# A change to a kernel

A Trainium2 kernel in Tile. Each change is traced through the code before it is run; then its result is given, and at the end why.

## The inputs

From the reference program:

~~~python
D_MODEL = 2048
BATCH = 1
SEQ = 256
DEPTH = 2
DEC_BATCH = 8
DEC_SEQ = 4
PAST_LEN = 2048
PAGE_SIZE = 128
S5_WIDTH = D_MODEL // 2
CONV_WIDTH = D_MODEL - S5_WIDTH
S5_GROUP_CH = 16
S5_GROUPS = S5_WIDTH // S5_GROUP_CH
S5_STATE = 64
IN_COLS = S5_WIDTH + 2 * CONV_WIDTH
CONV_K = 31
D_FF = (11 * D_MODEL) // 4
FFN_K = 3
PE_DIM = 256
LN_EPS = 1e-5
DT_MIN = 1e-3
DT_MAX = 1e-1
ALPHA = (2.0 * DEPTH) ** 0.25
BETA = (8.0 * DEPTH) ** -0.25
kernel_name = "hymba_s5_conformer_convffn_deepnorm_step"
~~~

The reference program's inputs, by name, type and shape:

~~~text
x_prompt: float32 [1, 256, 2048]
x_sample: float32 [8, 4, 2048]
state_s5_re: float32 [2, 8, 64, 64]
state_s5_im: float32 [2, 8, 64, 64]
cache_conv: float32 [2, 8, 30, 1024]
cache_ffn_conv: float32 [2, 8, 2, 11264]
p_prompt: float32 [2, 1, 256, 256]
p_sample: float32 [2, 8, 4, 256]
w_in: float32 [2, 2048, 3072]
s5_lam_re: float32 [2, 64, 64]
s5_lam_im: float32 [2, 64, 64]
s5_log_dt: float32 [2, 64]
s5_b_re: float32 [2, 64, 64, 16]
s5_b_im: float32 [2, 64, 64, 16]
s5_c_re: float32 [2, 64, 16, 64]
s5_c_im: float32 [2, 64, 16, 64]
s5_d: float32 [2, 64, 16]
s5_w_glu: float32 [2, 1024, 1024]
conv_w: float32 [2, 31, 1024]
conv_b: float32 [2, 1024]
conv_ln_g: float32 [2, 1024]
conv_ln_b: float32 [2, 1024]
w_out: float32 [2, 2048, 2048]
ln1_g: float32 [2, 2048]
ln1_b: float32 [2, 2048]
ffn_w_up: float32 [2, 2048, 11264]
ffn_conv_w: float32 [2, 3, 11264]
ffn_conv_b: float32 [2, 11264]
ffn_w_down: float32 [2, 5632, 2048]
ln2_g: float32 [2, 2048]
ln2_b: float32 [2, 2048]
pe_w: float32 [2, 256, 2048]
pe_w_gate: float32 [2, 2048, 2048]
ln3_g: float32 [2, 2048]
ln3_b: float32 [2, 2048]
~~~

## The kernel

This version passes the check below. Parts that the changes do not touch are left out, as marked.

~~~python
from contextlib import ExitStack
import concourse.bass as bass
import concourse.tile as tile
from concourse import mybir
from concourse.masks import make_identity
F32 = mybir.dt.float32
F32R = mybir.dt.float32r
I32 = mybir.dt.int32
AF = mybir.ActivationFunctionType
OP = mybir.AluOpType
P = 128
DM = 2048
KD = DM // P
SEQ = 256
NB = 8
NT = 4
TOK = SEQ + NB * NT
DEPTH = 2
# ... lines 19 to 23 left out
CVC = 8
# ... lines 25 to 30 left out
CW = 30 + SEQ + 1
CS = CK - 1 + NT + 1
CBW = CW + NB * CS
STW = CBW - 3
EW = 2 + SEQ + NB * 6
TG = TOK // 3
STEP = 4
NCH = TOK // STEP
UB = 8
SB = 8
SPLIT_AHEAD = 2
RAW_BUFS = 4
SUB_BUFS = 5
LO_BUFS = 4
RATE = (1.05, 0.9)
SETUP_RATE = 3
BANK = 1400.0
TICK = 2
U_LAG = 8000.0
BACK_LAG = 7000.0
LOAD_LAG = 8000.0
PS_LAG = 1500.0
PJ_LAG = 6000.0
Q_LAG = 3000.0
W1 = 8
MEAN = 4
B_LAG = 6000.0
M0_LAG = 8000.0
# ... lines 59 to 64 stand in the diff
NATIVE = 10
G_CUT = (32, 40, 64, 64)
U_AT = {1: [4], 2: [5], 3: [6], 4: [7]}
PRM = {}
_o = 0
for _n, _w in (("ln1_g", 16), ("ln1_b", 16), ("ln2_g", 16), ("ln2_b", 16),
               ("conv_b", 8), ("conv_ln_g", 8), ("conv_ln_b", 8), ("s5_d", 8),
               ("ffn_conv_w0", 88), ("ffn_conv_w1", 88), ("ffn_conv_w2", 88), ("ffn_conv_b", 88)):
    PRM[_n] = _o
    _o += _w
NPRM = _o
NMIX = PRM["ffn_conv_w0"]
EPARTS = ((0, 1), (2, 3, 4, 5), (6, 7), (8, 9), (10, 11, 12, 13), (14, 15))
def _order(mat, ms, ks, g):
    ms, ks = list(ms), list(ks)
    out = [(mat, k, m) for k in ks for m in ms[:g]]
    for m in ms[g:]:
        out += [(mat, k, m) for k in ks]
    return out
def layer_phases():
    ph = [("u0", _order("w_in", range(4), range(KD), 4))]
    for j in range(CVC):
        ph.append((f"p{j}", _order("w_in", [8 + j, 16 + j], range(KD), 0)))
        if j in U_AT:
            ph.append((f"v{j}", _order("w_in", U_AT[j], range(KD), 0)))
    ph.append(("g", _order("s5_w_glu", range(8), range(8), 4)))
    ph.append(("o", _order("w_out", range(KD), range(KD), 5)))
    for z, ms in enumerate(EPARTS[:3]):
        ph.append((f"e{z}", _order("pe_w", ms, range(PEK), 0)))
    j0 = 0
    for h, n in enumerate(FH):
        ms = [m for j in range(j0, j0 + n) for m in (j, FF + j)]
        ph.append((f"up{h}", _order("ffn_w_up", ms, range(KD), 5 if h == 0 else 0)))
# ... lines 98 to 101 left out
        ph.append((f"dn{h}", dn))
        j0 += n
    for z, ms in enumerate(EPARTS[3:]):
        ph.append((f"e{3 + z}", _order("pe_w", ms, range(PEK), 0)))
    ph.append(("pg", _order("pe_w_gate", range(KD), range(KD), 5)))
    return ph
PHASES = layer_phases()
NBLK = sum(len(b) for _, b in PHASES)
NUNIT = NBLK // UB
assert NUNIT * UB == NBLK
class Meter:
    def __init__(self, core, eng):
        self.core, self.eng = core, eng
    def __getattr__(self, name):
        f = getattr(self.eng, name)
        def call(out, *args, **kw):
# ... lines 118 to 122 left out
            self.core.dve_c = max(self.core.dve_c, self.core.pe_t) + cost
# ... lines 124 to 129 left out
        return self.t[ix[1]]
class Core:
    def __init__(self, tc, a, ctx):
        self.tc, self.nc, self.a, self.ctx = tc, tc.nc, a, ctx
        self.V = Meter(self, tc.nc.vector)
        self.pe_t = self.pe_l = self.dve_t = self.dve_c = 0.0
        self.freed = []
        self.scan = None
        self.rate = SETUP_RATE
        self.bg = []
        self.late, self.timed = [], []
        self.evq, self.ev_pos, self.acc_n = [], 0, 0
        self.lz, self.lz_n = None, 0
        self.pos = 0
        self.next_dma = 0
        self.next_hi = 0
        self.next_lo = 0
        self.raw = {}
# ... lines 148 to 153 stand in the diff
            u = self.next_dma
            t = self.wp.tile([P, UB * P], F32, tag="wraw", name="wraw", bufs=RAW_BUFS)
            self.nc.sync.dma_start(t, self.a["wts"][u])
            self.raw[u] = t
            self.next_dma += 1
    def stream_hi(self, upto):
        upto = min(upto, self.nblk // SB - 1)
        while self.next_hi <= upto:
            s = self.next_hi
            if s < NATIVE:
                self.stream_dma(s)
                self.sub[s] = [self.raw.pop(s)]
                self.next_hi += 1
                self.stream_dma(s + RAW_BUFS - 1)
                continue
            self.stream_dma(s + 1)
            hi = self.wp.tile([P, SB * P], F32R, tag="whi", name="whi", bufs=SUB_BUFS)
            self.nc.scalar.activation(hi, self.raw[s], AF.Copy)
            self.sub[s] = [hi]
            self.next_hi += 1
    def stream_lo(self, upto):
        upto = min(upto, self.nblk // SB - 1)
        while self.next_lo <= upto:
# ... lines 177 to 182 left out
            self.V.tensor_tensor(lo, self.raw.pop(s), self.sub[s][0].bitcast(F32), OP.subtract)
            self.sub[s].append(lo)
            self.next_lo += 1
            self.freed.append((s + RAW_BUFS, self.dve_c + FREE_LAG))
    def next_block(self):
        s, o = divmod(self.pos, SB)
        if o == 0:
# ... lines 190 to 193 left out
            self.sub.pop(s - 1, None)
        if o % TICK == 0:
            if s < NATIVE:
                self.need(2 * s + o // 4)
            self.tick()
        self.pos += 1
        return [w[:, o * P:(o + 1) * P] for w in self.sub[s]]
    def start(self, gen, rate):
        b = [gen, rate, 0.0]
        self.bg.append(b)
        return b
    def defer(self, n, fn):
        self.late.append([n, fn])
    def at(self, ns, fn):
        self.timed.append((self.pe_t + ns, fn))
    def run_timed(self, force=False):
        for x in list(self.timed):
# ... lines 211 to 216 stand in the diff
    def tick(self):
        for x in self.late:
            x[0] -= 1
        while self.late and self.late[0][0] <= 0:
            self.late.pop(0)[1]()
        while self.freed and self.freed[0][1] <= self.pe_t:
            self.stream_dma(self.freed.pop(0)[0])
        self.run_timed()
        if self.scan:
            self.scan[2] = min(self.scan[2] + self.rate * (self.pe_t - self.pe_l), BANK)
            while self.scan and self.scan[2] > 0 and self.step(self.scan):
                pass
        self.pe_l = self.pe_t
        for b in list(self.bg):
            if b is self.scan:
                continue
            b[2] = min(b[2] + b[1], 2 * b[1])
            while b[2] > 0 and self.step(b):
                pass
    def step(self, b):
        t = self.dve_t
        try:
            cost = next(b[0])
        except StopIteration:
            if b in self.bg:
                self.bg.remove(b)
            if b is self.scan:
                self.scan = None
            return False
        if cost is None:
            return False
        b[2] -= self.dve_t - t if b is self.scan else cost
        return True
    def finish(self, b):
        while b in self.bg:
            self.step(b)
            self.run_timed(True)
    def among(self, gens):
        while gens:
# ... lines 256 to 276 left out
    def need(self, k):
        while self.lz is not None and self.lz_n <= k + LOOK:
# ... lines 279 to 283 left out
    def acc_tile(self):
        while self.evq and self.evq[0][0] <= self.acc_n - 5:
            self.evict()
        self.acc_n += 1
        return self.ps.tile([P, 512], F32, tag="acc", name="acc", bufs=5)
    def evict(self):
        self.evq.pop(0)[1]()
# ... lines 291 to 296 left out
    def run(self, blocks, xs, evac, sums=None, wide=False):
# ... lines 298 to 300 left out
        for _, k, m in blocks:
# ... lines 302 to 306 left out
            if m not in accs:
                if wide and len(accs) == 4:
                    accs[m] = (1 << 30, self.ps.tile([P, 512], F32, tag="one", name="acc5", bufs=1))
                else:
                    t = self.acc_tile()
                    accs[m] = (self.acc_n, t)
            out = accs[m][1][:, :TOK]
            n = seen[m]
            first, last = n == 0, n == tot[m] - 1
            if len(w) == 1:
                self.pe_t += 485.0
                nc.tensor.matmul(out, w[0], self.x32[k], start=first, stop=last)
            else:
                xh, xl = xs(k)
                self.pe_t += 400.0
                nc.tensor.matmul(out, w[0], xh, start=first, stop=False)
                if k == k0 and not last and (pend or not seen[m]):
                    nc.tensor.matmul(out, w[1], xh, start=False, stop=False)
                    pend.append((out, w[0], xl))
                else:
                    nc.tensor.matmul(out, w[0], xl, start=False, stop=False)
                    nc.tensor.matmul(out, w[1], xh, start=False, stop=last)
            seen[m] += 1
            if last:
                a, t = accs.pop(m)
# ... lines 332 to 337 stand in the diff
        for b in range(4):
            c = slice(32 * b, 32 * b + 32)
            self.nc.tensor.matmul(out[c], w[:, c], x, start=start, stop=stop, tile_position=(0, 32 * b))
    def ln_begin(self, n):
        return {"n": n, "i": 0}
    def ln_tile(self, tag, bufs=1):
        return self.lp.tile([P, TOK], F32, tag=tag, name=tag, bufs=bufs)
    def ln_banks(self, st, n):
        if st["n"] != DM:
            return [self.acc_tile() for _ in range(n)]
        t = self.ps.tile([P, 2, 512], F32, tag="two", name="lnp", bufs=1)
        return [t[:, i] for i in range(n)]
    def ln_acc(self, st, v, last=False):
        nc = self.nc
        i = st["i"]
        st["i"] += 1
        if i == 0:
            def mean():
                cps = self.ln_banks(st, 1)[0]
                nc.tensor.matmul(cps[:, :TOK], self.ones_d, v, start=True, stop=True)
                st["c"], st["s1"], st["s2"] = self.ln_tile("ln_c"), self.ln_tile("ln_s1"), self.ln_tile("ln_s2")
                nc.scalar.activation(st["c"], cps[:, :TOK], AF.Copy, scale=float(DM) / P)
                st["v0"] = v
            def first():
                self.V.tensor_tensor(v, v, st["c"], OP.subtract)
                nc.scalar.activation(st["s2"], v, AF.Square)
            self.defer(st.get("mean", 2) if st["n"] == DM else MEAN, mean)
            self.defer(2, first)
            return
        def shift():
            if not (last and st.get("pre")):
                self.V.tensor_tensor(v, v, st["c"], OP.subtract)
            st["q"] = self.ln_tile("ln_q", 1)
            nc.scalar.activation(st["q"], v, AF.Square)
        def add():
            if last:
                st["tail"] = (v, st["q"])
                return
            self.V.tensor_tensor(st["s1"], st["v0"] if i == 1 else st["s1"], v, OP.add)
            self.V.tensor_tensor(st["s2"], st["s2"], st["q"], OP.add)
        self.defer(1, shift)
        self.defer(2, add)
    def ln_pre(self, st, v, scale=1.0):
# ... lines 381 to 384 left out
    def ln_finish(self, st, fill=None, keep=False, subs=()):
# ... lines 386 to 393 left out
        st["md"], st["r"] = b1[:, :TOK], b0[:, 8:8 + TOK]
# ... lines 395 to 400 left out
        nc.tensor.matmul(b1[:, :TOK], full, st["s1"], start=True, stop=False)
        fill(0)
        stats(1, 0, tail[0])
        nc.tensor.matmul(b1[:, :TOK], full, tail[0], start=False, stop=True)
# ... lines 405 to 409 left out
        def sub(n=1):
            while subs and n:
                subs.pop(0)()
# ... lines 413 to 446 left out
        nc.tensor.matmul(b0[:, 8:8 + TOK], self.ones_d[:TG], dg.rearrange("p z t -> p (z t)"),
# ... lines 448 to 474 left out
    def prm(self, name, i):
        if name in ("ln3_g", "ln3_b"):
            return self.ln3[:, self.layer, int(name == "ln3_b"), i:i + 1]
        o = PRM[name] + i
        if o >= NMIX:
            return self.parf[:, o - NMIX:o - NMIX + 1]
        return self.par[:, o:o + 1]
    def ln_layer(self, st, which, fill=None):
        nc = self.nc
        early = 2 if which == 3 else 2
        self.ln_finish(st, fill, subs=[lambda m=m: self.ln_sub(st, self.x32[m]) for m in range(early)])
        gb = [(self.prm(f"ln{which}_g", m), self.prm(f"ln{which}_b", m)) for m in range(KD)]
        def norm(m):
            t = self.ln_scale(st, self.x32[m])
            g, b = gb[m]
            nc.scalar.activation(self.xh[m], t, AF.Identity, bias=b, scale=g)
            nc.scalar.activation(self.x32[m], t, AF.Identity, bias=b, scale=g)
# ... lines 492 to 497 left out
    def setup(self, mp):
        nc, a = self.nc, self.a
        C = DEPTH * NPAIR
        V = self.V
        room = [(self.stack_tile(mp).rearrange("p s w -> p (s w)"), 4 * STW // C)]
        room += [(self.sm[n].rearrange("p q i m -> p (q i m)"), k) for n, k in (("e", 16), ("o", 13))]
        used = [0]
        def tl(w=C):
            k = -(-w // C)
            while used[0] + k > room[0][1]:
                room.pop(0)
# ... lines 509 to 511 left out
            return room[0][0][:, o:o + w]
# ... lines 513 to 516 left out
        def exp_parts(x, y, n, r, acc, si):
# ... lines 518 to 522 left out
            V.tensor_scalar(acc, r, 1.0 / 40320.0, None, op0=OP.mult)
            for f in (5040.0, 720.0, 120.0, 24.0, 6.0, 2.0, 1.0):
                V.scalar_tensor_tensor(acc, acc, 1.0 / f, r, op0=OP.add, op1=OP.mult)
            V.tensor_scalar(si.bitcast(I32), n, 127.0, 8388608.0, op0=OP.add, op1=OP.mult)
            return acc, si
# ... lines 528 to 618 left out
        self.pe_t += 1700.0
# ... lines 620 to 624 left out
    def wait(self, ns):
        t = self.pe_t + ns
        for _ in range(40):
            if self.pe_t >= t:
                return
            yield None
    def until(self, t):
        yield from self.wait(t - self.pe_t)
    def big_tile(self):
        return self.pp.tile([P, 4 * STW], F32R, tag="big", name="big", bufs=1)
    def stack_tile(self, mp, j=0):
        if j % 2:
            return self.big_tile().bitcast(F32).rearrange("p (s w) -> p s w", s=4)
        return mp.tile([P, 4, STW], F32, tag="stack", name="stack", bufs=1)
# ... lines 639 to 665 left out
    def s5_out(self, l, c, cc, bc, pw, bs, work):
# ... lines 667 to 670 left out
        cb = cc.rearrange("p q i o -> p q (i o)").rearrange("p q (k w) -> p q k w", k=1).to_broadcast(shp)
        ap = [self.aP[:, i, :, sl].rearrange("p k q -> p q k").rearrange("p q (k o) -> p q k o", o=1)
              .to_broadcast(shp) for i in range(2)]
        V.tensor_tensor(m1, cb, ap[0], OP.mult)
        V.tensor_tensor(m2, cb, ap[1], OP.mult)
        yield 1.0
        V.tensor_tensor(pw[:, :, 0, 1:5], m1[:, :, :, :CIN], m2[:, :, :, CIN:], OP.subtract)
        V.scalar_tensor_tensor(pw[:, :, 1, 1:5], m1[:, :, :, CIN:], -1.0, m2[:, :, :, :CIN],
                               op0=OP.mult, op1=OP.subtract)
        nc.scalar.activation(pw[:, :, 0, 0], cc[:, :, 0], AF.Copy)
        nc.scalar.activation(pw[:, :, 1, 0], cc[:, :, 1], AF.Copy, scale=-1.0)
        yield 1.0
        shp = [P, 4, 2 * CIN]
        s1, s2 = work(shp), work(shp)
        bb = bc.rearrange("p q i o -> p q (i o)")
        qq = [self.q[:, i, sl].rearrange("p (q o) -> p q o", o=1).to_broadcast(shp) for i in range(2)]
        V.tensor_tensor(s1, bb, qq[0], OP.mult)
        V.tensor_tensor(s2, bb, qq[1], OP.mult)
        for g in range(2):
            h = slice(g * ST, (g + 1) * ST)
            V.tensor_tensor(bs[h, :, 0, g], s1[h, :, :CIN], s2[h, :, CIN:], OP.subtract)
            V.tensor_tensor(bs[h, :, 1, g], s1[h, :, CIN:], s2[h, :, :CIN], OP.add)
        yield 1.0
    def s5_steps(self, bs, pw, kp):
# ... lines 695 to 700 stand in the diff
                                 pw[:, q, i, 0:4].rearrange("p k o -> p (k o)"), start=(i == 0), stop=(i == 1),
                                 tile_position=(0, 32 * q))
        kv = kps[:, :4 * CIN].rearrange("p (k o) -> p k o", o=CIN)
        for g in range(2):
            nc.scalar.activation(kp[:, 3:7, g], kv, AF.Copy, scale=self.mask2[:, g:g + 1])
    def s5_early(self, l, pool):
        nc, V, eng = self.nc, self.V, self.nc.sync
        def once(n, shp):
            return pool.tile(shp, F32, name=n, tag=n, bufs=1)
        pw, bs, kp = once("pw", [P, 4, 2, 5, CIN]), once("bsm", [P, 4, 2, 2, CIN]), once("kp", [P, 7, 2, CIN])
        sd = once("s5de", [P, S5C])
        o = PRM["s5_d"]
        eng.dma_start(sd, self.a["prm"][l][:, o:o + S5C])
        nc.gpsimd.memset(bs, 0.0)
        nc.gpsimd.memset(kp[:, 0:3], 0.0)
        def work(shp):
            n = 1
# ... lines 718 to 746 left out
    def s5(self, l, mp):
# ... lines 748 to 768 left out
        def work(shp):
            while finals:
                finals.pop(0)()
# ... lines 772 to 809 left out
        def load_u(c):
            us = mp.tile([P, 4, NCH], F32, name="ust", tag="ust", bufs=2)
            d = self.u_d[c][0].rearrange("(q c) s n -> c q s n", q=4)
            for s in range(4):
                nc.sync.dma_start(us[32 * s:32 * s + 32], d[:, :, s])
            return us
        def make_e(c, bt, qb=None):
            m = bt
            if not early:
                m = work([P, 4, 2, ST])
                yield from self.s5_into(m, bt, qb)
            mf = m.rearrange("p q i s -> p (q i) s")
            ef = em.rearrange("p q i m -> p (q i) m")
            for g in range(2):
                nc.scalar.activation(ef[:, :, g * ST:(g + 1) * ST], mf, AF.Copy, scale=self.mask2[:, g:g + 1])
        def make_o(c, cc, bc=None):
            if early:
                pk = cc
# ... lines 828 to 834 stand in the diff
                self.at(PS_LAG + 500.0, lambda: state.update(k=False))
                yield None
                k0 = kp[:, 3].rearrange("p g o -> p (g o)")
                V.scalar_tensor_tensor(k0, self.eye, self.prm("s5_d", c), k0, op0=OP.mult, op1=OP.add)
                kd = self.dp.tile([P, 7 * 2 * CIN], F32, tag="k_d", name="k_d", bufs=2)
                G.dma_start(kd, kp.rearrange("p k g o -> p (k g o)"))
                pk = pw[:, :, :, 1:5]
            while state["p"] < c - 1:
                yield None
            of = om.rearrange("p q i (r g o) -> p (q i) r g o", g=2, o=CIN)
            pf = pk.rearrange("p q i k o -> p (q i) k o")
            for g in range(2):
                h = slice(g * ST, (g + 1) * ST)
                nc.scalar.activation(of[h, :, :, g], pf[h], AF.Copy)
            if early:
                self.at(PS_LAG, lambda: state.update(o=c))
                return
            def back():
                load_t(c, kd)
                self.at(LOAD_LAG, lambda: state.update(o=c))
            self.at(BACK_LAG, back)
        def tables(c):
            tb = mp.tile([P, 2, N4], I32, tag="stb", name="stb", bufs=1)
            shp = [P, 4, NCH]
            f = self.fint[:, cols(c)].rearrange("p (q o) -> p q o", o=1).to_broadcast(shp)
            n = self.tix.rearrange("p (o n) -> p o n", o=1).to_broadcast(shp)
            tv = tb.rearrange("p k (q n) -> p k q n", n=NCH)
            G.tensor_tensor(tv[:, 1], n, f, OP.mult)
            G.tensor_tensor(tb[:, 0], tb[:, 1], self.quart.to_broadcast([P, N4]), OP.add)
            m = self.mag[:, cols(c)].rearrange("p (q o) -> p q o", o=1).to_broadcast(shp)
            k = self.keep.rearrange("p (o n) -> p o n", o=1).to_broadcast(shp)
            for i in range(2):
                G.tensor_tensor(d0[:, i], k, m, OP.mult)
            f = tb.bitcast(F32)
            self.at(2500.0, lambda: nc.scalar.activation(f, tb, AF.Sin, scale=6.283185307179586 / 4294967296.0))
            return f
# ... lines 871 to 876 stand in the diff
            return v
        def scan(c, v, tb):
            shp = [P, 2, N4]
            cosb, sinb = [tb[:, k:k + 1].to_broadcast(shp) for k in range(2)]
            A, B = work(shp), work(shp)
            V.tensor_tensor(A, v[:, :, :N4], cosb, OP.mult)
            V.tensor_tensor(B, v[:, :, :N4], sinb, OP.mult)
            yield 1.0
            V.tensor_tensor(A[:, 0], A[:, 0], B[:, 1], OP.add)
            V.tensor_tensor(A[:, 1], A[:, 1], B[:, 0], OP.subtract)
            yield 1.0
            Af = A.rearrange("p r t -> p (r t)")
            V.tensor_tensor_scan(Af, d0.rearrange("p r q n -> p (r q n)"), Af, 0.0, OP.mult, OP.add)
            yield 1.0
            V.tensor_tensor(B, A, cosb, OP.mult)
            yield 1.0
            V.tensor_tensor(A, A, sinb, OP.mult)
            yield 1.0
            Av, Bv = [t.rearrange("p r (q n) -> p r q n", n=NCH) for t in (A, B)]
            e = SEQ // STEP
            while state["p"] < c - 1:
                yield None
            for i in range(2):
                G.tensor_copy(H[:, i, :, e:], h0[:, 4 * c:4 * c + 4, i])
            V.tensor_tensor(H[:, 0, :, 1:e], Bv[:, 0, :, 0:e - 1], Av[:, 1, :, 0:e - 1], OP.subtract)
            V.tensor_tensor(H[:, 1, :, 1:e], Av[:, 0, :, 0:e - 1], Bv[:, 1, :, 0:e - 1], OP.add)
            yield 1.0
            def final():
                f = fin[:, 4 * c:4 * c + 4]
                G.tensor_tensor(f[:, :, 0, 0:1], Bv[:, 0, :, e - 1:e], Av[:, 1, :, e - 1:e], OP.subtract)
                G.tensor_tensor(f[:, :, 1, 0:1], Av[:, 0, :, e - 1:e], Bv[:, 1, :, e - 1:e], OP.add)
                for i in range(2):
                    G.tensor_tensor(f[:, :, i, 1:], f[:, :, i, 1:], Bv[:, i, :, e:], OP.add)
            finals.append(final)
# ... lines 911 to 916 stand in the diff
                self.strips(o, om[:, q, 0], H[:, 0, q], False, False)
                self.strips(o, om[:, q, 1], H[:, 1, q], False, True)
            return y
        def gelu(c, y):
            y5 = mp.tile([P, N4], F32, tag="y5", name="y5", bufs=1)
            w = mp.tile([P, N4], F32, tag="yw", name="yw", bufs=1)
            nc.scalar.activation(w, y[:, :N4], AF.Square)
            nc.scalar.activation(y5, y[:, :N4], AF.Copy)
            self.at(PS_LAG + 1000.0, lambda: state.update(y=False))
            nc.scalar.activation(w, w, AF.Identity, bias=1.0, scale=0.044715)
            yield from self.wait(1500.0)
            V.tensor_tensor(w, w, y5, OP.mult)
            nc.scalar.activation(w, w, AF.Tanh, scale=0.7978845608028654)
            yield from self.wait(1000.0)
            V.scalar_tensor_tensor(w, w, 1.0, y5, op0=OP.add, op1=OP.mult)
            d = self.dp.tile([P, 4, NCH], F32, tag="y_d", name="y_d", bufs=2)
            G.dma_start(d, w.rearrange("p (q n) -> p q n", n=NCH))
            dv = d.rearrange("(r c) q n -> c r q n", r=4)
            u = self.u32[c].rearrange("p (r n) -> p r n", r=4)
            def back():
                for q in range(4):
                    nc.sync.dma_start(u[32 * q:32 * q + 32], dv[:, :, q])
                self.gdone.append((c, self.pe_t + LOAD_LAG))
# ... lines 940 to 942 left out
        state = {"i": -1, "p": -1, "e": -1, "o": -1, "y": False, "k": False}
        finals = []
        def prep():
            if l == 0:
                yield from self.wait(Q_LAG)
            while l and not self.u_d:
# ... lines 949 to 952 left out
            for c in range(S5C):
                while state["i"] < c - 1:
                    yield None
                yield from make_e(c, *ge)
                state["e"] = c
                if c + 1 < S5C:
                    self.at(B_LAG, lambda: nxt.append(load_e(c + 1, nc.sync)))
                yield from make_o(c, *go)
                if c + 1 < S5C:
                    go = load_o(c + 1, nc.sync)
                    while not nxt:
                        yield None
                    ge = nxt.pop()
                    yield from self.wait(3000.0)
            self.rate = RATE[l]
        def main():
            if l == 0:
                yield from self.wait(M0_LAG)
            G.memset(om, 0.0)
# ... lines 972 to 978 stand in the diff
                state["i"] = c
                yield from self.wait(PS_LAG)
                yield from scan(c, v, tb)
                if c + 1 < S5C:
                    tb = tables(c + 1)
                streams.insert(0, tail(c, us.pop(c)))
        def loads():
            for c in range(S5C):
                while c not in self.u_d or state["p"] < c - 2:
                    yield None
                yield from self.until(self.u_d[c][1])
                us[c] = load_u(c)
                self.at(LOAD_LAG, lambda c=c: ready.add(c))
        def tail(c, us):
# ... lines 993 to 999 stand in the diff
            state["p"] = c
            yield from self.wait(PS_LAG)
            yield from gelu(c, y)
        nxt = []
        go0 = load_o(0, nc.gpsimd)
        bt0 = None if early else self.s5_load(l, 0, mp, nc.gpsimd, "b")
        if l:
            G.tensor_copy(kp[:, 0, 0, 0:1], self.x32[0][:, 0:1])
        G.memset(bs, 0.0)
        G.memset(kp[:, 0:3], 0.0)
        G.memset(H[:, :, :, 0:1], 0.0)
        if l == 0:
            self.rate = SETUP_RATE
            yield from self.setup(mp)
        us, ready = {}, set()
        streams = [loads(), prep(), main()]
        yield from self.among(streams)
        nc.gpsimd.dma_start(a["fin"][l], fin)
    def mixer(self, l, ph):
        nc, a = self.nc, self.a
        V = self.V
        with self.tc.tile_pool(name="mx", bufs=1) as mp:
            self.u32 = [mp.tile([P, TOK], F32, name=f"u32_{c}", tag=f"u32_{c}") for c in range(S5C)]
            cvo = [mp.tile([P, TOK], F32, name=f"cvo_{c}", tag=f"cvo_{c}") for c in range(CVC)]
            self.u_d, self.gdone = {}, []
            scan = self.scan = self.start(self.s5(l, mp), 0.0)
            def ev_u(m, acc):
                t = self.u32[m].rearrange("p (s n) -> p s n", s=STEP)
                nc.scalar.activation(t, acc.rearrange("p (n s) -> p s n", s=STEP), AF.Copy)
                d = self.dp.tile([P, STEP, NCH], F32, tag=f"u_d{m}", name=f"u_d{m}", bufs=1)
                nc.gpsimd.dma_start(d, t)
                self.u_d[m] = (d, self.pe_t + U_LAG)
            self.run(ph["u0"], self.xs, ev_u)
            cst = self.ln_begin(CVC * P)
            stacks, cbuf, cws = {}, {}, {}
            def taps(j):
                cws[j] = mp.tile([P, 4, 8, 32], F32, tag="cw", name="cw", bufs=1)
                nc.gpsimd.dma_start(cws[j], a["convw"][l, j])
            def stack(j):
                cb, d = cbuf.pop(j)
                out = self.stack_tile(mp, j)
                def back(eng):
                    for s in range(4):
                        eng.dma_start(out[32 * s:32 * s + 32], d[:, s:s + STW].rearrange("(b c) w -> c b w", b=4))
                back(nc.gpsimd if j < CVC - 1 else nc.sync)
                nc.gpsimd.dma_start(a["convo"][l, j], d)
                stacks[j] = out
            def window(t, b, off):
                w = t[:, b, off:off + (NB - 1) * CS + NT]
                return bass.AP(tensor=w.tensor, offset=w.offset, ap=[list(w.ap[0]), [CS, NB], [1, NT]])
            gsplit = set()
            def split_g(force=False, n=S5C):
                while n and self.gdone and (force or self.gdone[0][1] <= self.pe_t):
                    c = self.gdone.pop(0)[0]
# ... lines 1054 to 1082 stand in the diff
                        part["v"] = t
                        return
                    nc.scalar.activation(t, acc, AF.Tanh, scale=0.5)
                    v = part["v"]
                    def glu():
                        V.scalar_tensor_tensor(cb[:, 30:30 + SEQ], t[:, :SEQ], 1.0, v[:, :SEQ],
                                               op0=OP.add, op1=OP.mult)
                        new = cb[:, CW:].rearrange("p (b t) -> p b t", t=CS)[:, :, CK - 1:CK - 1 + NT]
                        V.scalar_tensor_tensor(new, t[:, SEQ:].rearrange("p (b t) -> p b t", t=NT), 1.0,
                                               v[:, SEQ:].rearrange("p (b t) -> p b t", t=NT),
                                               op0=OP.add, op1=OP.mult)
                        nc.gpsimd.dma_start(d, cb)
# ... lines 1095 to 1107 stand in the diff
                split_g()
                while k not in gsplit:
                    self.step(scan)
                    self.run_timed(True)
                    split_g(True)
                return self.xh[8 + k], self.xl[8 + k]
            def ev_g(m, acc):
                t = mp.tile([P, TOK], F32, tag="cvt", name="gt", bufs=3)
                nc.scalar.activation(t, acc, AF.Tanh, scale=0.25)
                w = mp.tile([P, TOK], F32, tag="cvt", name="gt", bufs=3)
                V.scalar_tensor_tensor(w.rearrange("p (n s) -> p s n", s=STEP),
                                       t.rearrange("p (s n) -> p s n", s=STEP), 1.0,
                                       self.u32[m].rearrange("p (s n) -> p s n", s=STEP), op0=OP.add, op1=OP.mult)
# ... lines 1121 to 1131 stand in the diff
            self.flush()
            self.ln_finish(cst, lambda z: z and fill(z), keep=True)
            th = {}
            def c_norm(j):
                t = self.ln_scale(cst, cvo[j])
                nc.scalar.activation(cvo[j], t, AF.Identity, bias=self.prm("conv_ln_b", j),
                                     scale=self.prm("conv_ln_g", j))
                nc.scalar.activation(t, cvo[j], AF.Tanh, scale=0.5)
                th[j] = t
            def c_silu(j):
                V.scalar_tensor_tensor(cvo[j], th.pop(j), 1.0, cvo[j], op0=OP.add, op1=OP.mult)
                self.split_hi(8 + j, cvo[j], 0.5)
            self.lazy(self.pipeline(CVC, ((0, lambda j: self.ln_sub(cst, cvo[j])), (1, c_norm), (2, c_silu),
                                          (3, lambda j: self.split_lo(8 + j, cvo[j], 0.5)))))
            if G_CUT[2] < G_CUT[3]:
                fill(2)
            self.load_p(l, mp)
            st = self.ln_begin(DM)
# ... lines 1150 to 1152 left out
            def ev_o(m, acc):
                V.scalar_tensor_tensor(self.x32[m], self.x32[m], 1.0 if m == KD - 1 else ALPHA, acc,
                                       op0=OP.mult, op1=OP.add)
                self.ln_acc(st, self.x32[m], m == KD - 1)
# ... lines 1157 to 1160 left out
    def load_p(self, l, mp):
        nc = self.nc
        t = self.big_tile()
        self.phi, self.plo = [t[:, i * PEK * TOK:(i + 1) * PEK * TOK].rearrange("p (k t) -> p k t", k=PEK)
                              for i in range(2)]
        p32 = mp.tile([P, PEK, TOK], F32, name="p32", tag="sw", bufs=4)
# ... lines 1167 to 1169 left out
    def embed_part(self, ph, z, e):
        self.run(ph[f"e{z}"], lambda k: (self.phi[:, k], self.plo[:, k]),
                 lambda m, acc: self.nc.scalar.activation(e[m % 8], acc, AF.Copy, scale=0.5))
    def ffn(self, l, ph, st, e8):
        nc, a = self.nc, self.a
        V = self.V
        with self.tc.tile_pool(name="ff", bufs=1) as fp:
            self.parf = fp.tile([P, NPRM - NMIX], F32, name="parf", tag="parf")
            nc.sync.dma_start(self.parf, a["prm"][l][:, NMIX:])
# ... lines 1179 to 1183 left out
            hh = [fp.tile([P, TOK], F32R, name=f"hh{i}", tag=f"hh{i}") for i in range(nh)]
            hl = [fp.tile([P, TOK], F32R, name=f"hl{i}", tag=f"hl{i}") for i in range(nh)]
# ... lines 1186 to 1189 left out
            def ev_up(m, acc):
# ... lines 1191 to 1194 left out
                es = e[:, 2 + SEQ:].rearrange("p (b x) -> p b x", x=6)
                nc.gpsimd.tensor_copy(es[:, :, 0:2], cache[:, z])
                nc.scalar.activation(e[:, 2:2 + SEQ], acc[:, :SEQ], AF.Copy)
                nc.scalar.activation(es[:, :, 2:6], acc[:, SEQ:].rearrange("p (b t) -> p b t", t=NT), AF.Copy)
                o = fp.tile([P, EW], F32, tag="fo", name="fo", bufs=3)
                w = EW - 2
                nc.scalar.activation(o[:, :w], e[:, 2:EW], AF.Identity,
                                     bias=self.prm("ffn_conv_b", m), scale=self.prm("ffn_conv_w2", m))
                V.scalar_tensor_tensor(o[:, :w], e[:, 1:EW - 1], self.prm("ffn_conv_w1", m), o[:, :w],
                                       op0=OP.mult, op1=OP.add)
                V.scalar_tensor_tensor(o[:, :w], e[:, 0:EW - 2], self.prm("ffn_conv_w0", m), o[:, :w],
                                       op0=OP.mult, op1=OP.add)
                nc.gpsimd.tensor_copy(stage[:, z, :, 0], e[:, SEQ:EW:6])
                nc.gpsimd.tensor_copy(stage[:, z, :, 1], e[:, SEQ + 1:EW:6])
# ... lines 1209 to 1211 left out
                g = half.pop(j)
# ... lines 1213 to 1215 left out
                h = th[:, :TOK]
                V.tensor_tensor(h[:, :SEQ], g[:, :SEQ], o[:, :SEQ], OP.mult)
                V.tensor_tensor(h[:, SEQ:].rearrange("p (b t) -> p b t", t=NT),
# ... lines 1219 to 1224 left out
            def ev_d0(m, acc):
                V.scalar_tensor_tensor(self.x32[m], self.x32[m], ALPHA, acc, op0=OP.mult, op1=OP.add)
            def ev_dn(m, acc):
                V.tensor_tensor(self.x32[m], self.x32[m], acc, OP.add)
                if last:
                    self.ln_acc(st, self.x32[m], m == KD - 1)
# ... lines 1231 to 1247 left out
    def samp4(self, t):
        w = t[:, SEQ + 2:SEQ + 2 + (NB - 1) * 6 + NT]
        return bass.AP(tensor=w.tensor, offset=w.offset, ap=[list(w.ap[0]), [6, NB], [1, NT]])
    def embed(self, l, ph, st, e8):
        nc, a = self.nc, self.a
        V = self.V
        with self.tc.tile_pool(name="pg", bufs=1) as ep:
            e = e8 + [ep.tile([P, TOK], F32, name=f"e{m}", tag=f"e{m}") for m in range(8, KD)]
# ... lines 1256 to 1258 left out
            def ev(m, acc):
                t = ep.tile([P, TOK], F32, tag="et", name="et", bufs=2)
                nc.scalar.activation(t, acc, AF.Tanh, scale=0.5)
                V.scalar_tensor_tensor(t, t, 1.0, e[m], op0=OP.add, op1=OP.mult)
                V.scalar_tensor_tensor(self.x32[m], self.x32[m], 1.0 if m == KD - 1 else ALPHA, t,
                                       op0=OP.mult, op1=OP.add)
                self.ln_acc(st3, self.x32[m], m == KD - 1)
                if m == 6:
                    self.ln_pre(st3, self.x32[KD - 1], ALPHA)
            self.run(ph["pg"], self.xs, ev, wide=True)
# ... lines 1269 to 1273 left out
        def out(m):
            t = self.ln_scale(st3, self.x32[m])
            nc.scalar.activation(self.x32[m], t, AF.Identity, bias=self.prm("ln3_b", m), scale=self.prm("ln3_g", m))
# ... lines 1277 to 1279 left out
    def build(self):
# ... lines 1281 to 1288 left out
        self.x32 = [pp.tile([P, TOK], F32, name=f"x32_{k}") for k in range(KD)]
        self.xh = [pp.tile([P, TOK], F32R, name=f"xh_{k}") for k in range(KD)]
        self.xl = [pp.tile([P, TOK], F32R, name=f"xl_{k}") for k in range(KD)]
# ... lines 1292 to 1306 left out
        e = SEQ // STEP
# ... lines 1308 to 1320 left out
        C = DEPTH * NPAIR
# ... lines 1322 to 1327 left out
        for l in range(DEPTH):
            self.layer = l
            self.par = pp.tile([P, NMIX], F32, name="par", tag="par", bufs=1)
            nc.sync.dma_start(self.par, a["prm"][l][:, :NMIX])
            st = self.mixer(l, ph)
            with tc.tile_pool(name="e8", bufs=1) as ep:
                e8 = [ep.tile([P, TOK], F32, name=f"e{m}", tag=f"e{m}") for m in range(8)]
# ... lines 1335 to 1340 left out
def _pack(inp):
# ... lines 1342 to 1355 left out
    def feat(xp, xs):
        x = np.concatenate([xp.reshape(SEQ, -1), xs.reshape(NB * NT, -1)], 0)
        return np.ascontiguousarray(x.T)
    o["xt"] = feat(f["x_prompt"], f["x_sample"]).reshape(KD, P, TOK)
    o["pt"] = np.stack([feat(f["p_prompt"][l], f["p_sample"][l]).reshape(PEK, P, TOK).transpose(1, 0, 2)
                        for l in range(DEPTH)])
    prm = np.zeros((DEPTH, P, NPRM), np.float32)
    for l in range(DEPTH):
        def put(name, v):
            v = v.reshape(-1, P).T
            prm[l, :, PRM[name]:PRM[name] + v.shape[1]] = v
        for n in ("ln1_g", "ln1_b", "ln2_g", "ln2_b", "conv_b", "conv_ln_g", "conv_ln_b",
# ... lines 1368 to 1371 left out
    o["prm"] = prm
    o["ln3"] = np.stack([f[n].reshape(DEPTH, KD, P) for n in ("ln3_g", "ln3_b")], 1).transpose(3, 0, 1, 2)
# ... lines 1374 to 1376 left out
    o["s5par"] = np.stack([st(f["s5_lam_re"]), st(f["s5_lam_im"]), st(ld)], 1)
    b = np.stack([f[n].reshape(DEPTH, S5C, 4, 2, ST, CIN) for n in ("s5_b_re", "s5_b_im")], 4)
    b = b.transpose(0, 1, 3, 6, 2, 4, 5).reshape(DEPTH, S5C, 1, 32, 4, 2, ST)
    o["s5b"] = np.broadcast_to(b, (DEPTH, S5C, 4, 32, 4, 2, ST)).reshape(DEPTH, S5C, P, 4, 2, ST)
    def by_state(names, order):
        v = np.stack([f[n].transpose(order).reshape(DEPTH, NPAIR, 2, ST, CIN) for n in names], 2)
# ... lines 1383 to 1385 left out
    o["h0"] = np.stack([f[n].reshape(DEPTH, NB, NPAIR, 2, ST).transpose(0, 3, 4, 2, 1).reshape(DEPTH, P, NPAIR, NB)
                        for n in ("state_s5_re", "state_s5_im")], 3)
    cw = np.zeros((DEPTH, CVC, 4, 32, 4, 8, 32), np.float32)
    w = np.zeros((DEPTH, 32, CVC * P), np.float32)
    w[:, :CK] = f["conv_w"]
    w = w.reshape(DEPTH, 8, 4, CVC, 4, 32).transpose(0, 3, 2, 5, 4, 1)
    for i in range(32):
        cw[:, :, :, i, :, :, i] = w[:, :, :, i]
    o["convw"] = cw.reshape(DEPTH, CVC, P, 4, 8, 32)
    cv = np.zeros((DEPTH, CVC, P, CBW), np.float32)
    cc = f["cache_conv"].reshape(DEPTH, NB, CK - 1, CVC, P).transpose(0, 3, 4, 1, 2)
    for b in range(NB):
        cv[..., CW + b * CS:CW + b * CS + CK - 1] = cc[:, :, :, b]
# ... lines 1399 to 1405 left out
OUTS = {
    "y": (KD, P, TOK),
    "fin": (DEPTH, P, NPAIR, 2, 9),
    "convo": (DEPTH, CVC, P, CBW),
    "ffno": (DEPTH, P, FF, 2, 9, 2),
}
def _unpack(r):
    import numpy as np
    y = r["y"].reshape(DM, TOK)
    yp = np.ascontiguousarray(y[:, :SEQ].T).reshape(1, SEQ, DM)
    ys = np.ascontiguousarray(y[:, SEQ:].T).reshape(NB, NT, DM)
# ... lines 1417 to 1419 left out
    cp = np.ascontiguousarray(co[..., SEQ:SEQ + CK - 1].transpose(0, 3, 1, 2)).reshape(DEPTH, 1, CK - 1, CVC * P)
    cs = co[..., CW:].reshape(DEPTH, CVC, P, NB, CS)[..., NT:NT + CK - 1]
    cs = np.ascontiguousarray(cs.transpose(0, 3, 4, 1, 2)).reshape(DEPTH, NB, CK - 1, CVC * P)
# ... lines 1423 to 1440 left out
~~~

## The check

Each version is built for the chip and then run in the instruction-level simulator with its race detector on. The run must end, and the outputs must be finite and agree with the reference within bounds. A version can fail by a data race, a semaphore race, a deadlock, NaN or inf, wrong values, a read of memory that it has not written, or a refusal by the build. The simulator fills memory that was never written with NaN and refuses most reads of bytes that still belong to an earlier tile. Tile gives a tile its slot at its first write; tiles of one tag take their slots in the order in which the code first writes them, while other ready work may be reordered; a deadlock over slots is found when the kernel is built.

## Change 1, to the kernel above

~~~diff
--- before.py
+++ after.py
@@ -59,6 +59,8 @@
 L0_LAG = 4000.0
 LOOK = 1
 FREE_LAG = 500.0
+ISSUE_SPAN = 6000.0
+ISSUE_MAX = 420
 EARLY_LAG = 7000.0
 EARLY_RATE = 0.5
 EV_GAP = 10
@@ -148,6 +150,7 @@
         self.sub = {}
         self.nblk = DEPTH * NBLK
         self.early = {}
+        self.side, self.issued = [], []
     def stream_dma(self, upto):
         upto = min(upto, self.nblk // UB - 1)
         while self.next_dma <= upto:
@@ -211,6 +214,11 @@
             if force or x[0] <= self.pe_t:
                 self.timed.remove(x)
                 x[1]()
+    def room(self, n):
+        self.issued = [x for x in self.issued if x[0] > self.pe_t - ISSUE_SPAN]
+        return sum(x[1] for x in self.issued) + n <= ISSUE_MAX
+    def spent(self, n):
+        self.issued.append((self.pe_t, n))
     def flush(self):
         while self.late:
             self.late.pop(0)[1]()
@@ -332,6 +340,8 @@
                 self.evq.append((a, lambda m=m, t=t: evac(m, t[:, :TOK])))
             if self.evq and self.pos - self.ev_pos >= EV_GAP:
                 self.evict()
+            if self.side:
+                self.side.pop(0)()
         while self.evq:
             self.evict()
     def strips(self, out, w, x, start, stop):
@@ -695,6 +705,7 @@
         nc = self.nc
         kps = self.ps.tile([P, 512], F32, tag="one", name="kps", bufs=1)
         self.pe_t += 400.0
+        self.spent(64)
         for i in range(2):
             for q in range(4):
                 nc.tensor.matmul(kps[32 * q:32 * q + 32, :4 * CIN], bs[:, q, i].rearrange("p g c -> p (g c)"),
@@ -828,7 +839,7 @@
             else:
                 yield from self.s5_out(l, c, cc, bc, pw, bs, work)
                 yield from self.wait(PJ_LAG)
-                while state["y"]:
+                while state["y"] or not self.room(64):
                     yield None
                 state["k"] = True
                 self.s5_steps(bs, pw, kp)
@@ -871,6 +882,7 @@
         def inject(us):
             v = self.ps.tile([P, 2, 512], F32, tag="two", name="bu", bufs=1)
             self.pe_t += 1000.0
+            self.spent(128)
             for q in range(4):
                 for i in range(2):
                     self.strips(v[:, i, q * NCH:(q + 1) * NCH], em[:, q, i], us[:, q], True, True)
@@ -911,6 +923,7 @@
         def project(c, us):
             y = self.ps.tile([P, 512], F32, tag="one", name="y", bufs=1)
             self.pe_t += 1500.0
+            self.spent(192)
             for q in range(4):
                 o = y[:, q * NCH:(q + 1) * NCH]
                 self.strips(o, tms[c % 2][:, q], us[:, q], True, False)
@@ -972,7 +985,7 @@
             tb = tables(0)
             initial()
             for c in range(S5C):
-                while c not in ready or state["e"] < c:
+                while c not in ready or state["e"] < c or not self.room(128):
                     yield None
                 self.rate = RATE[l]
                 v = inject(us[c])
@@ -993,7 +1006,7 @@
             yield from self.wait(PJ_LAG)
             while finals:
                 finals.pop(0)()
-            while state["o"] < c or state["k"]:
+            while state["o"] < c or state["k"] or not self.room(192):
                 yield None
             state["y"] = True
             y = project(c, us)
@@ -1054,29 +1067,41 @@
                     self.split_x(8 + c, self.u32[c])
                     gsplit.add(c)
                     n -= 1
-            def conv(j):
-                st, cw = stacks.pop(j), cws.pop(j)
-                o = self.acc_tile()
-                for k in range(8):
-                    self.tick()
+            def conv(j, behind=None):
+                st, cw, o = stacks.pop(j), cws.pop(j), []
+                def step(k):
+                    if not k:
+                        o.append(self.acc_tile())
                     self.pe_t += 500.0
+                    self.spent(32)
                     if j == CVC - 3 and k >= 4:
                         split_g(n=1)
                     for b in range(4):
-                        nc.tensor.matmul(o[32 * b:32 * b + 32, :SEQ], cw[:, b, k], st[:, b, 4 * k:4 * k + SEQ],
+                        nc.tensor.matmul(o[0][32 * b:32 * b + 32, :SEQ], cw[:, b, k], st[:, b, 4 * k:4 * k + SEQ],
                                          start=(k == 0), stop=False, tile_position=(0, 32 * b))
                     for b in range(4):
-                        nc.tensor.matmul(o[32 * b:32 * b + 32, SEQ:TOK], cw[:, b, k], window(st, b, CW + 4 * k),
+                        nc.tensor.matmul(o[0][32 * b:32 * b + 32, SEQ:TOK], cw[:, b, k],
+                                         window(st, b, CW + 4 * k),
                                          start=False, stop=(k == 7), tile_position=(0, 32 * b))
-                nc.scalar.activation(cvo[j], o[:, :TOK], AF.Identity, bias=self.prm("conv_b", j))
-                self.ln_acc(cst, cvo[j], j == CVC - 1)
+                    if k == 7:
+                        nc.scalar.activation(cvo[j], o[0][:, :TOK], AF.Identity, bias=self.prm("conv_b", j))
+                        self.ln_acc(cst, cvo[j], j == CVC - 1)
+                        if behind:
+                            behind()
+                return [lambda k=k: step(k) for k in range(8)]
+            def conv_now(j):
+                while self.side:
+                    self.side.pop(0)()
+                for f in conv(j):
+                    self.tick()
+                    f()
             for j in range(CVC):
                 cb = mp.tile([P, CBW], F32, tag="cbuf", name="cbuf", bufs=1)
                 nc.gpsimd.dma_start(cb, a["convi"][l, j])
                 d = self.dp.tile([P, CBW], F32, tag="cb_d", name="cb_d", bufs=2)
                 cbuf[j] = (cb, d)
                 part = {}
-                def ev(m, acc):
+                def ev(m, acc, cb=cb, d=d, part=part):
                     t = mp.tile([P, TOK], F32, tag="cvt", name="cvt", bufs=3)
                     if m < 16:
                         nc.scalar.activation(t, acc, AF.Copy, scale=0.5)
@@ -1095,13 +1120,18 @@
                         part["done"] = True
                     self.defer(2, glu)
                 self.run(ph[f"p{j}"], self.xs, ev)
-                if j > 1:
-                    conv(j - 2)
-                if j:
-                    taps(j - 1)
+                def behind(j=j):
+                    if j:
+                        taps(j - 1)
+                    stack(j)
                 while "done" not in part:
                     self.late.pop(0)[1]()
-                stack(j)
+                while self.side:
+                    self.side.pop(0)()
+                if j > 1:
+                    self.side = conv(j - 2, behind)
+                else:
+                    behind()
                 if j in U_AT:
                     self.run(ph[f"v{j}"], self.xs, ev_u)
             def xs_g(k):
@@ -1121,11 +1151,11 @@
                 self.split_x(m, w, 0.25)
             sums = self.sums(ph["g"])
             self.run(ph["g"][:G_CUT[0] - 12], xs_g, ev_g, sums)
-            conv(CVC - 2)
+            conv_now(CVC - 2)
             taps(CVC - 1)
             self.run(ph["g"][G_CUT[0] - 12:G_CUT[0]], xs_g, ev_g, sums)
             self.finish(scan)
-            conv(CVC - 1)
+            conv_now(CVC - 1)
             def fill(z):
                 self.run(ph["g"][G_CUT[z]:G_CUT[z + 1]], xs_g, ev_g, sums)
             fill(0)
~~~

### Trace

1. The hunks in order.
 - Constants `ISSUE_SPAN = 6000.0` and `ISSUE_MAX = 420`, and the lists `side` and `issued`.
 - `room`/`spent` keep Python-side accounting of matmuls against `pe_t`; no memory is touched.
 - `run` pops one entry of `self.side` per block.
 - `spent(64)`, `spent(128)` and `spent(192)` go into `s5_steps`, `inject` and `project`, and `room` joins three yield loops. These concern tags "one" and "two".
 - `conv` becomes eight closures holding one "acc" bank. `conv_now` drains and runs at once.
 - `ev` binds `cb, d, part` as defaults.
 - `behind` defers `taps(j - 1)` and `stack(j)`, affecting tags "cw", "stack", "big" and "cb_d".

2. New names. `self.room` is a method, while `setup` has a local list `room`; a bare local name cannot shadow an attribute. `self.side, self.issued` are created in `__init__`, before any use. `o` is a list filled by `o.append(self.acc_tile())` at k = 0, and `o[0]` is read only from there on. `lambda k=k` and `def behind(j=j)` bind early, so no loop variable leaks.

3. Are the popped entries present? `st, cw, o = stacks.pop(j), cws.pop(j), []` runs when the list is built.
 - j=0: `behind()` gives stack 0.
 - j=1: `behind()` gives taps 0 and stack 1.
 - j=2: `conv(0, behind)` pops stack 0 and cw 0, both there.
 - j=3: the drain `while self.side: self.side.pop(0)()` has run conv 0 and behind(2), giving taps 1 and stack 2; conv(1) finds both.
 - j=7: conv(5) needs cw 5, from behind(6), which that iteration's drain finished.
 - `conv_now(CVC - 2)` drains first, so taps 6 and stack 7 exist. The explicit `taps(CVC - 1)` then serves conv 7.

 No key is missing.

4. Single-buffer tags. `stack(j)` takes the slot that conv j-2 read (even "stack", odd "big"), and `taps(j - 1)` takes the "cw" slot that conv j-2 read. `behind()` is called at k == 7, after the last matmul of conv j-2 in program order. Each new first write thus follows every accessor of the old tile. Tile owns the semaphores, so the release is tracked.

5. Does the delayed `stack(j)` lose its DRAM source? Tag "cb_d" is declared with `bufs=2`. `d` of j is read by behind(j), finished no later than the drain in iteration j+1. The third tile, j+2, is first written by its `glu` in iteration j+2. At most j and j+1 are live. "cbuf" has one buffer, and its last reader is `dma_start(d, cb)` inside `glu`; `while "done" not in part` still forces that within the iteration. The `cb` of j+1 is loaded afterwards.

6. PSUM "acc", five banks. In p3 to p7 one or two weight accumulators are live, plus the conv bank over blocks 0 to 7, and during v2 the mean bank. The tight place is `ph["g"]`: its first 32 blocks are k-major over four m. The order is a0 at block 0, conv 5 after it, then a1, a2, a3: five of five. Conv 5 ends after block 7 and ACT reads it into `cvo[5]`. After 20 blocks `conv_now(CVC - 2)` asks for a sixth tile while a0 to a3 are open, as their sums finish only at block 32. Must it wait on a0? Slots come from a free pool rather than a fixed rotation, and conv 5's bank has no later accessor. Conv 6 therefore gets that bank without depending on a0. The earlier text put conv 5 ahead of a0, so five banks sufficed there too.

7. Accumulation bits. Conv writes quadrant b with `start=(k == 0)` on columns 0 to 255 and then columns 256 to 287 with start False. The Trainium skill's PSUM page says a first_mm clears the whole bank on the quadrants written, so the second group overwrites at k = 0 and adds from then on. Interleaved weight matmuls hit other banks, because two live tiles never share one. The sums hold.

8. Does `split_g(n=1)` in conv 5 overwrite live data? It rewrites `xh[8 + c]`, which p7 reads. Conv 5 is built only after `self.run(ph["p7"])`, so those reads precede it. In phase g `xs_g` returns `xh[8 + k]` only once k is in `gsplit`, and each `gdone` entry is popped once.

9. Deferred order. `ln_acc` entries stay first in, first out, and conv 0 still comes first, so `mean` sets `st["c"]` before any `shift`. The removed `self.tick()` in conv is replaced by ticks from the host run, and `conv_now` keeps its own.

10. Can `room` spin for ever? `wait` is bounded by `for _ in range(40)`; the new loops are not. `xs_g` and `finish` step the scan while no block is issued, so `pe_t` moves only by what the scan itself issues. Right after conv 6 the window holds 8 × 32 = 256 over 3500 ns, and 256 + 192 = 448 exceeds 420. Were `xs_g(5)` then still waiting for an unissued `project`, the build would never end.

11. Is that state reached? `gelu` must be followed by a DRAM round trip with `LOAD_LAG` of 8000 before a chunk counts as done, so an untroubled schedule has its projects out well before their k. In the p phases a conv step comes every 900 ns or so, about 213 to 224 per window, and 224 + 192 = 416 still fits. One chunk costs 384 issues. The throttle delays work but leaves ample throughput. At `finish`, `xs_g(7)` has already demanded the last chunk. The scan's pace rests on lines left out, so the spin is possible but not shown.

12. Exclusion on "one". `state["y"]` and `state["k"]` are set with no yield after their loops, so `kps` and `y` still alternate. Extra `room` failures only postpone them.

13. Weighing. No race, missing write or illegal operand appears. The riskiest new access is conv 6's bank in phase g, closed by conv 5's `nc.scalar.activation(cvo[j], o[0][:, :TOK], ...)` at block 7. The remaining risk is the unbounded `room` loop under forced stepping, a hang at build. The forecast is a pass, with deadlock or hang as the main alternative.

Verdict before the run: it passes the check (chance of passing: 70 in 100).

### Result

The version passed the check. It also gave the right result on a Trainium2 chip.

## Why change 1 passed

A near version deadlocked:

~~~text
DeadlockException: Deadlock detected!
Tile cbuf_2934 (needed by I-2935, InstDMACopy from kernel.py::1100) is waiting for a slot of tag 'cbuf' (without tag= or offset=, a tile's tag is its name) of pool 'mx' (bufs=1); all of that tag's slots are held by cbuf_2643.
If the tiles on a line above must be live at the same time, raise bufs= for their tag or give some of them another tag.
  line 1467, in kernel: with tile.TileContext(nc) as tc:
~~~

From that version to this one:

~~~diff
--- before.py
+++ after.py
@@ -1121,10 +1121,10 @@
                     self.defer(2, glu)
                 self.run(ph[f"p{j}"], self.xs, ev)
-                def behind(j=j, part=part):
+                def behind(j=j):
                     if j:
                         taps(j - 1)
-                    while "done" not in part:
-                        self.late.pop(0)[1]()
                     stack(j)
+                while "done" not in part:
+                    self.late.pop(0)[1]()
                 while self.side:
                     self.side.pop(0)()
~~~

The most fragile place is the single "cbuf" slot (`tag="cbuf"`, `bufs=1`). Each iteration of the p loop opens with `nc.gpsimd.dma_start(cb, a["convi"][l, j])`. The last printed accesses of the previous `cb`, its two writes and `nc.gpsimd.dma_start(d, cb)`, sit in the deferred `glu`. The passing version keeps `while "done" not in part:` in the loop body, right after `self.run(ph[f"p{j}"], self.xs, ev)`. So `glu` j is always issued before the load of j+1.

The near version moved that loop into `behind`, which runs at k == 7 of the spread conv. For j = 2, 3 and 4 the v run's 16 blocks run all eight conv steps, and its ticks have issued `glu` before the next load. From j = 5 `U_AT` has no entry, so the load for j = 6 can come before `glu` 5. It then waits for a slot whose release depends on work that the code writes after it.

The message names cbuf_2934 waiting while cbuf_2643 holds the slot. The layer and j are likely, not shown. The rule, that a slot's last accessor must be issued before the next tile's first write where one engine issues both in written order, is inferred from the code and the message.

The trace in hindsight. The forecast was right. Step 5 decided it: `while "done" not in part` "still forces that within the iteration".

Step 6 is false in "in p3 to p7 one or two weight accumulators are live, plus the conv bank over blocks 0 to 7". `self.side` is filled after p{j}, so convs 0 to 2 run in v2, v3 and v4, conv 3 in p6, conv 4 in p7 and conv 5 in g; p3 to p5 carry none. Its bank count for g stands. For the same reason step 3 is false in crediting the drains of iterations 3 and 7: v2 and p7 had already run conv 0 with behind(2) and conv 4 with behind(6), and those drains find `self.side` empty. No key is missing all the same.

Step 11 gives an average as the low end of "about 213 to 224 per window": steps cost 32 each, so six or seven give 192 or 224. The fit at 416 holds if nothing else was issued in the window. Its `LOAD_LAG` argument does not cover the forced path: `split_g(True)` in `xs_g` takes a chunk without waiting out that lag.

Step 10's endless spin is settled for this build by the pass. Step 11 rested partly on left-out lines.

To carry over. When work that used to run inside a loop iteration is deferred into a queue of closures, check each single-buffered tag: where one engine issues both in written order, the old tile's last accessor must still be issued before the next iteration's first write, including iterations with no extra phase in between.
